# A change to a kernel

A Trainium2 kernel in Tile. Each change is traced through the code before it is run; then its result is given, and at the end why.

## The inputs

From the reference program:

~~~python
D_MODEL = 1024
BATCH = 1
SEQ = 4096
DEPTH = 1
CHUNK = 64
EPS = 1e-6
D_MIX = D_MODEL
A_WIDTH = D_MIX // 4
A_HEADS = 4
A_HEAD_DIM = A_WIDTH // A_HEADS
SGU_BLOCK = 128
B_WIDTH = D_MIX // 4
POOL_WINDOWS = (2, 4, 8, 16)
B_GROUPS = len(POOL_WINDOWS)
B_GROUP_DIM = B_WIDTH // B_GROUPS
C_WIDTH = D_MIX - A_WIDTH - B_WIDTH
C_HEADS = 8
C_HEAD_DIM = C_WIDTH // C_HEADS
CONV_WIDTH = 4
LRU_C = 8.0
SPLIT_SIZES = (A_WIDTH, A_WIDTH, A_WIDTH, B_WIDTH, B_WIDTH, C_WIDTH, C_WIDTH)
D_IN = sum(SPLIT_SIZES)
SPLIT_POINTS = tuple(int(v) for v in np.cumsum(SPLIT_SIZES)[:-1])
kernel_name = 'hybrid_sgu_pool_rglru_parallel_heads'
_drawn_inputs = setup_inputs
def setup_inputs(seed: int = 0) -> dict:
    key = jax.random.key(seed)
    ks = jax.random.split(key, 20)
    f32 = jnp.float32
    x = jax.random.normal(ks[0], (BATCH, SEQ, D_MODEL), f32)
    norm_g = 1.0 + 0.1 * jax.random.normal(ks[1], (DEPTH, D_MODEL), f32)
    w_in = jax.random.normal(ks[2], (DEPTH, D_MODEL, D_IN), f32) * D_MODEL ** -0.5
    sgu_norm_g = 1.0 + 0.1 * jax.random.normal(ks[3], (DEPTH, A_WIDTH), f32)
    sgu_w = jax.random.normal(ks[4], (DEPTH, A_HEADS, SGU_BLOCK, SGU_BLOCK), f32) * SGU_BLOCK ** -0.5
    sgu_b = 1.0 + 0.1 * jax.random.normal(ks[5], (DEPTH, A_HEADS, SGU_BLOCK), f32)
    pool_w = jax.random.normal(ks[6], (DEPTH, B_GROUPS, B_GROUP_DIM, B_GROUP_DIM), f32) * B_GROUP_DIM ** -0.5
    pool_b = 0.02 * jax.random.normal(ks[7], (DEPTH, B_WIDTH), f32)
    pool_scale = 1.0 + 0.1 * jax.random.normal(ks[8], (DEPTH, B_WIDTH), f32)
    conv_w = jax.random.normal(ks[9], (DEPTH, CONV_WIDTH, C_WIDTH), f32) * CONV_WIDTH ** -0.5
    conv_b = 0.02 * jax.random.normal(ks[10], (DEPTH, C_WIDTH), f32)
    lru_wa = jax.random.normal(ks[11], (DEPTH, C_HEADS, C_HEAD_DIM, C_HEAD_DIM), f32) * C_HEAD_DIM ** -0.5
    lru_ba = 0.02 * jax.random.normal(ks[12], (DEPTH, C_WIDTH), f32)
    lru_wx = jax.random.normal(ks[13], (DEPTH, C_HEADS, C_HEAD_DIM, C_HEAD_DIM), f32) * C_HEAD_DIM ** -0.5
    lru_bx = 0.02 * jax.random.normal(ks[14], (DEPTH, C_WIDTH), f32)
    u = jax.random.uniform(ks[15], (DEPTH, C_WIDTH), f32, 0.9, 0.999)
    a0 = u ** (1.0 / LRU_C)
    lru_lambda = jnp.log(a0) - jnp.log1p(-a0)
    branch_norm_g = 1.0 + 0.1 * jax.random.normal(ks[16], (DEPTH, D_MIX), f32)
    w_out = jax.random.normal(ks[17], (DEPTH, D_MIX, D_MODEL), f32) * D_MIX ** -0.5
    final_g = 1.0 + 0.1 * jax.random.normal(ks[18], (D_MODEL,), f32)
    return {'x': x, 'norm_g': norm_g, 'w_in': w_in, 'sgu_norm_g': sgu_norm_g, 'sgu_w': sgu_w,
            'sgu_b': sgu_b, 'pool_w': pool_w, 'pool_b': pool_b, 'pool_scale': pool_scale,
            'conv_w': conv_w, 'conv_b': conv_b, 'lru_wa': lru_wa, 'lru_ba': lru_ba,
            'lru_wx': lru_wx, 'lru_bx': lru_bx, 'lru_lambda': lru_lambda,
            'branch_norm_g': branch_norm_g, 'w_out': w_out, 'final_g': final_g}
def setup_inputs(seed=0):
    import zlib
    import numpy as np
    out = dict(_drawn_inputs(seed))
    spreads = {}
    factors = {'sgu_norm_g': 12.946, 'sgu_b': 10.163, 'pool_b': 7.492, 'lru_ba': 29.703, 'lru_bx': 26.156}
    for name, (base, spread) in spreads.items():
        noise = np.random.default_rng([zlib.crc32(name.encode()), seed]).standard_normal(out[name].shape)
        drawn = base * np.exp(spread * noise) if base else spread * noise
        out[name] = __import__('jax').numpy.asarray(drawn.astype(out[name].dtype))
    for name, factor in factors.items():
        out[name] = (out[name] * factor).astype(out[name].dtype)
    return out
~~~

## The kernel

This version passes the check below. Parts that the changes do not touch are left out, as marked.

~~~python
import math
from contextlib import ExitStack
import concourse.bass as bass
import concourse.tile as tile
from concourse import mybir
from concourse._compat import with_exitstack
from concourse.masks import make_identity
F16 = mybir.dt.float16
F32 = mybir.dt.float32
F32R = mybir.dt.float32r
I32 = mybir.dt.int32
AF = mybir.ActivationFunctionType
ALU = mybir.AluOpType
AX = mybir.AxisListType
P = 128
D = 1024
S = 4096
T = 512
NCH = S // T
KT = D // P
NB = T // P
EPS = 1e-6
WINDOWS = (2, 4, 8, 16)
NG, CW, CB, BA, BX, LAM, PB, PS, BG, INVW, WM, ICNT = 0, 8, 24, 28, 32, 36, 40, 42, 44, 52, 54, 56
SG = ICNT + 32
NPAR = SG + 2
U0, V0, AZ0, BX0, BZ0, CX0, CZ0 = 0, 256, 512, 768, 1024, 1280, 1792
GROUPS = (CX0, V0, U0, CX0 + 256, AZ0, CZ0, BX0, CZ0 + 256, BZ0)
BY_SUM = (V0, U0)
BY_SQUARES = (CZ0, CZ0 + 256, BZ0, AZ0)
GI = {c: i for i, c in enumerate(GROUPS)}
@with_exitstack
def hybrid_kernel(ctx, tc, xT, x, w_in, w_out, par, sgu_wT, sgu_b, pool_w, gates_w, final_g, out):
    nc = tc.nc
    V, A, G, PE = nc.vector, nc.scalar, nc.gpsimd, nc.tensor
    PSUM = bass.MemoryType.PSUM
    cst = ctx.enter_context(tc.tile_pool(name="cst", bufs=1))
    wts = ctx.enter_context(tc.tile_pool(name="wts", bufs=1))
    big = ctx.enter_context(tc.tile_pool(name="big", bufs=2))
    hp = ctx.enter_context(tc.tile_pool(name="hp", bufs=1))
    yp = ctx.enter_context(tc.tile_pool(name="yp", bufs=1))
    zp = ctx.enter_context(tc.tile_pool(name="zp", bufs=8))
    tmp = ctx.enter_context(tc.tile_pool(name="tmp", bufs=2))
    sml = ctx.enter_context(tc.tile_pool(name="sml", bufs=2))
    acc = ctx.enter_context(tc.tile_pool(name="acc", bufs=4, space=PSUM))
    aux = ctx.enter_context(tc.tile_pool(name="aux", bufs=4, space=PSUM))
    drm = ctx.enter_context(tc.tile_pool(name="drm", bufs=4, space=bass.MemoryType.DRAM))
    prm = cst.tile([P, NPAR], F32, name="prm")
    nc.sync.dma_start(out=prm, in_=par)
    def pc(c, n=1):
        return prm[:, c:c + n]
    means = cst.tile([P, 64], F32, name="means")
    G.memset(means[:, 0:32], 1.0 / 512)
    G.memset(means[:, 32:64], 1.0 / 256)
    mhalf = cst.tile([P, 12], F32, name="mhalf")
    V.memset(mhalf, -0.5)
    def exponent(dst, src):
        V.tensor_single_scalar(dst.bitcast(I32), src.bitcast(I32), 0x7F800000, op=ALU.bitwise_and)
    ones = cst.tile([P, P], F32, name="ones")
    V.memset(ones, 1.0)
    ident = cst.tile([P, P], F32, name="ident")
    make_identity(nc, ident)
    def col(name, n=1):
        return cst.tile([P, n], F32, name=name)
    def scr(name, n=1):
        return sml.tile([P, n], F32, name=name, bufs=2 if n < 3 else 1)
    def allmax(dst, src):
        maxima(src)(dst)
    def maxima(src):
        n = src.shape[-1]
        ps_ = aux.tile([P, T], F32, name="aux")
        PE.matmul(ps_[0:n, 0:P], src, ident, start=True, stop=True)
        mx = scr("amx")
        V.tensor_reduce(out=mx[0:n, 0:1], in_=ps_[0:n, 0:P], axis=AX.X, op=ALU.max)
        if n > 1:
            dg = scr("adg", n)
            V.tensor_scalar(out=dg[0:n, :], in0=ident[0:n, 0:n], scalar1=mx[0:n, 0:1], scalar2=None, op0=ALU.mult)
        else:
            dg = mx
        def spread(dst):
            PE.matmul(ps_[:, P:P + n], ones[0:n, :], dg[0:n, 0:n], start=True, stop=True)
            V.tensor_scalar_max(dst, ps_[:, P:P + n], 1e-30)
        return spread
    m = scr("wm")
    V.tensor_reduce(out=m, in_=pc(NG, 8), axis=AX.X, op=ALU.max, apply_absolute_value=True)
    ma = scr("wma")
    allmax(ma, m)
    eg = col("eg")
    exponent(eg, ma)
    ieg = scr("ws")
    V.reciprocal(out=ieg, in_=eg)
    gp = col("gp", 8)
    V.tensor_scalar(out=gp, in0=pc(NG, 8), scalar1=ieg, scalar2=512.0, op0=ALU.mult, op1=ALU.mult)
    WORK = {"t": 2, "th": 2, "a0": 1, "a1": 1, "tr": 1, "ti": 2, "cv": 1, "ext": 1, "ch": 2, "sq": 1, "Rx": 1}
    def work(shape, tag, dt=F32):
        return tmp.tile(shape, dt, name=tag, tag=tag, bufs=WORK[tag])
    def prep_first():
        xs = []
        ms = aux.tile([P, NB], F32, name="aux")
        for k in range(KT):
            xt = zp.tile([P, T], F32, name="hz")
            nc.sync.dma_start(out=xt, in_=xT[k * P:(k + 1) * P, 0:T])
            xs.append(xt)
            sq = work([P, T], ("a0", "a1", "t", "t", "ti", "ti", "a0", "a1")[k])
            A.activation(out=sq, in_=xt, func=AF.Square)
            for b in range(NB):
                PE.matmul(ms[:, b:b + 1], sq[:, b * P:(b + 1) * P], ones[:, 0:1], start=(k == 0 and b == 0), stop=(k == KT - 1 and b == NB - 1))
        load_group(0)
        rs = sml.tile([P, NB], F32, name="xrs")
        V.tensor_scalar(out=rs, in0=ms, scalar1=1.0 / D, scalar2=EPS, op0=ALU.mult, op1=ALU.add)
        G.tensor_tensor(out=rs, in0=rs, in1=mhalf[:, 0:NB], op=ALU.pow)
        rb = work([P, NB, P], "ti")
        R = aux.tile([P, T], F32, name="aux")
        for b in range(NB):
            V.tensor_scalar(out=rb[:, b, :], in0=ones, scalar1=rs[:, b:b + 1], scalar2=None, op0=ALU.mult)
            PE.matmul(R[:, b * P:(b + 1) * P], rb[:, b, :], ident, start=True, stop=True)
        h0 = wts.tile([P, 2, KT, T], F16, name="h0", tag="woh")
        for k, xt in enumerate(xs):
            hh, hl = h0[:, 0, k, :], h0[:, 1, k, :]
            V.scalar_tensor_tensor(out=xt, in0=xt, scalar=gp[:, k:k + 1], in1=R, op0=ALU.mult, op1=ALU.mult)
            behind.append(A.copy(out=hh, in_=xt).ins)
            behind.append((V if k % 2 else G).tensor_tensor(out=hl, in0=xt, in1=hh, op=ALU.subtract).ins)
        del behind[:-3]
        return [(h0[:, 0, k, :], h0[:, 1, k, :]) for k in range(KT)]
    def behind_last():
        return tc.issue_after(next(i for i in reversed(nc.cur_bb.bb.instructions) if i.engine == mybir.EngineType.Activation))
    stats = {}
    def stat_loads(n, bs):
        if n < NCH:
            for b in bs:
                xt = big.tile([P, D], F32, name="big")
                nc.sync.dma_start(out=xt, in_=x[n * T + b * P:n * T + (b + 1) * P, :])
                stats[b] = xt
    def stat_squares(n, bs):
        if n < NCH:
            if 0 in bs:
                stats["s"] = sml.tile([P, NB], F32, name="xssq")
            with behind_last():
                for b in bs:
                    A.activation(out=stats[b], in_=stats[b], func=AF.Square, accum_out=stats["s"][:, b:b + 1])
    def prep_stats(n):
        ssq = stats["s"]
        rs = sml.tile([P, NB], F32, name="xrs")
        V.tensor_scalar(out=rs, in0=ssq, scalar1=1.0 / D, scalar2=EPS, op0=ALU.mult, op1=ALU.add)
        G.tensor_tensor(out=rs, in0=rs, in1=mhalf[:, 0:NB], op=ALU.pow)
        rd = drm.tile([T], F32, name="rxd")
        nc.sync.dma_start(out=rd.rearrange("(b p) -> p b", p=P), in_=rs)
        R = work([P, T], "Rx")
        nc.sync.dma_start(out=R, in_=rd.partition_broadcast(P))
        return R
    hkeep = []
    def prep_h(n, R, ks=range(KT), hs=None):
        if not hkeep:
            for nm in ("hh", "hl"):
                hkeep.append(hp.tile([P, KT, T], F16, name=nm, tag=nm))
        hs = hs or []
# ... lines 157 to 165 left out
    group_dma, spare = {}, []
    wgh, wgl, ev, ev2 = [], [], col("ev", 9), col("ev2", 9)
    def load_group(g):
        open_group(g)()
    def open_group(g):
        c0 = GROUPS[g]
        m4 = sml.tile([P, 4], F32, name="wm4")
        if g == 2:
            spare.append(wts.tile([P, 2, KT, 256], F32, name="spare", tag="wol"))
        if g in (2, 3, 8):
            st = spare[0][:, g % 2, :, :]
        else:
            pool, tag = {0: (yp, "yl"), 1: (yp, "yh"), 4: (hp, "hh"), 5: (hp, "hl"), 6: (yp, "yl"), 7: (yp, "yh")}[g]
            st = pool.tile([P, KT, 256], F32, name=f"st{g}", tag=tag)
        hi = wts.tile([P, KT, 256], F16, name=f"wh{g}")
        for hf in range(2):
            t = st[:, 4 * hf:4 * hf + 4, :]
            group_dma[g] = nc.sync.dma_start(out=t, in_=w_in[hf * 512:(hf + 1) * 512, c0:c0 + 256].rearrange("(k p) c -> p k c", p=P))
            if c0 in BY_SUM:
                A.activation(out=hi[:, 4 * hf:4 * hf + 4, :], in_=t, func=AF.Abs, accum_out=m4[:, hf:hf + 1])
            elif c0 in BY_SQUARES:
                for i in range(2):
                    A.activation(out=hi[:, 4 * hf + 2 * i:4 * hf + 2 * i + 2, :], in_=t[:, 2 * i:2 * i + 2, :], func=AF.Square, accum_out=m4[:, 2 * hf + i:2 * hf + i + 1])
            else:
                V.tensor_reduce(out=m4[:, hf:hf + 1], in_=t, axis=AX.XY, op=ALU.max, apply_absolute_value=True)
        m = scr("wm")
        V.tensor_reduce(out=m, in_=m4[:, 0:4 if c0 in BY_SQUARES else 2], axis=AX.X, op=ALU.max)
        spread = maxima(m)
        lo = wts.tile([P, KT, 256], F16, name=f"wl{g}")
        wgh.append(hi)
        wgl.append(lo)
        def scale():
            ma = scr("wma")
            spread(ma)
            e = scr("we")
            up = 0
            if c0 in BY_SQUARES:
                V.tensor_scalar(out=e.bitcast(I32), in0=ma.bitcast(I32), scalar1=1, scalar2=0x7F800000, op0=ALU.logical_shift_right, op1=ALU.bitwise_and)
                up = 64
            else:
                exponent(e, ma)
            s = scr("ws")
            V.reciprocal(out=s, in_=e)
            V.tensor_scalar_mul(s, s, 2.0 ** (13 - up))
            V.tensor_scalar(out=ev[:, g:g + 1], in0=e, scalar1=eg, scalar2=2.0 ** (up - 22), op0=ALU.mult, op1=ALU.mult)
            V.tensor_scalar_mul(ev2[:, g:g + 1], ev[:, g:g + 1], 0.5)
            for hf in range(2):
                sl = slice(hf * 4, hf * 4 + 4)
                A.mul(out=hi[:, sl, :], in_=st[:, sl, :], mul=s)
                V.scalar_tensor_tensor(out=lo[:, sl, :], in0=st[:, sl, :], scalar=s, in1=hi[:, sl, :], op0=ALU.mult, op1=ALU.subtract)
        return scale
    def evc(c):
        g = GI[c]
        return ev[:, g:g + 1]
    behind = []
    hs = prep_first()
    later = ExitStack()
    for i in behind:
        later.enter_context(tc.issue_after(i))
    load_group(1)
    def stacked_weights(src, hi, lo, e):
        n = src.shape[1]
        w = big.tile([P, n, P], F32, name="gw", tag="big")
        nc.sync.dma_start(out=w, in_=src)
        m = scr("wm")
        V.tensor_reduce(out=m, in_=w, axis=AX.XY, op=ALU.max, apply_absolute_value=True)
        ma = scr("wma")
        allmax(ma, m)
        exponent(e, ma)
        g = scr("ws")
        V.reciprocal(out=g, in_=e)
        V.tensor_scalar_mul(g, g, 2.0 ** 13)
        A.mul(out=w, in_=w, mul=g)
        G.memset(hi, 0.0)
        G.memset(lo, 0.0)
        for q in range(2):
            h = slice(64 * q, 64 * q + 64)
            A.copy(out=hi[h, :, h], in_=w[h, :, h])
            G.tensor_tensor(out=lo[h, :, h], in0=w[h, :, h], in1=hi[h, :, h], op=ALU.subtract)
    cvw, cvb, isc, gsc = col("cvw", 16), col("cvb", 4), col("isc", 2), col("gsc", 2)
    gh = cst.tile([P, 8, P], F16, name="gh")
    gl = cst.tile([P, 8, P], F16, name="gl")
    ge = col("ge")
    stacked_weights(gates_w, gh, gl, ge)
    hb = col("hb", 8)
    V.tensor_scalar_mul(hb, pc(BA, 8), 0.5)
    def conv_scale(q):
        sl = slice(2 * q, 2 * q + 2)
        w8 = cvw[:, 8 * q:8 * q + 8]
        V.tensor_scalar(out=w8, in0=pc(CW + 8 * q, 8), scalar1=evc(CX0 + 256 * q), scalar2=2.0 ** 20, op0=ALU.mult, op1=ALU.mult)
        mc = scr("we", 2)
        V.tensor_reduce(out=mc, in_=w8.rearrange("p (j k) -> p j k", k=4), axis=AX.X, op=ALU.add, apply_absolute_value=True)
        ab = scr("ab", 2)
        V.scalar_tensor_tensor(out=ab, in0=pc(CB + 2 * q, 2), scalar=-1.0, in1=pc(CB + 2 * q, 2), op0=ALU.mult, op1=ALU.max)
        V.scalar_tensor_tensor(out=mc, in0=mc, scalar=2.0 ** 14, in1=ab, op0=ALU.mult, op1=ALU.add)
        mc1 = scr("wm")
        V.tensor_reduce(out=mc1, in_=mc, axis=AX.X, op=ALU.max)
        mc2 = scr("wma")
        allmax(mc2, mc1)
        ic = isc[:, q:q + 1]
        exponent(ic, mc2)
        V.tensor_scalar_mul(ic, ic, 2.0 ** -14)
        sc = scr("ws")
        V.reciprocal(out=sc, in_=ic)
        V.tensor_scalar(out=w8, in0=w8, scalar1=sc, scalar2=None, op0=ALU.mult)
        V.tensor_scalar(out=cvb[:, sl], in0=pc(CB + 2 * q, 2), scalar1=sc, scalar2=None, op0=ALU.mult)
        V.tensor_scalar(out=gsc[:, q:q + 1], in0=ge, scalar1=ic, scalar2=2.0 ** -14, op0=ALU.mult, op1=ALU.mult)
    spt = work([P, 36], "a1")
    nl = spt[:, 0:4]
    V.tensor_scalar_mul(nl, pc(LAM, 4), -1.0)
    na = spt[:, 4:8]
    V.tensor_tensor(out=na, in0=nl, in1=pc(LAM, 4), op=ALU.min)
    eb = spt[:, 8:12]
    V.memset(eb, math.e)
    ex = spt[:, 12:16]
    G.tensor_tensor(out=ex, in0=eb, in1=na, op=ALU.pow)
    den = spt[:, 16:20]
    V.tensor_scalar_add(den, ex, 2.0)
    V.reciprocal(out=den, in_=den)
    ss = spt[:, 20:24]
    V.tensor_tensor(out=ss, in0=ex, in1=den, op=ALU.mult)
    s2_ = spt[:, 24:28]
    V.tensor_tensor(out=s2_, in0=ss, in1=ss, op=ALU.mult)
    at = spt[:, 28:32]
    V.memset(at, 1.0 / 17)
    for k in range(15, 0, -2):
        V.tensor_tensor(out=at, in0=at, in1=s2_, op=ALU.mult)
        V.tensor_scalar_add(at, at, 1.0 / k)
    V.tensor_tensor(out=at, in0=at, in1=ss, op=ALU.mult)
    V.tensor_scalar_max(nl, nl, 0.0)
    sp = spt[:, 32:36]
    V.scalar_tensor_tensor(out=sp, in0=at, scalar=2.0, in1=nl, op0=ALU.mult, op1=ALU.add)
    sp2 = col("sp2", 4)
    V.tensor_scalar_mul(sp2, sp, 2.0)
    spm4 = col("spm4", 4)
    V.tensor_scalar_mul(spm4, sp, -4.0)
    swT = cst.tile([P, 4, P], F32, name="swT")
    nc.sync.dma_start(out=swT, in_=sgu_wT)
    G.memset(swT[64:128, :, 0:64], 0.0)
    sbT = cst.tile([P, 2, P], F32, name="sbT")
    for h in range(4):
        nc.sync.dma_start(out=sbT[64 * (h % 2):64 * (h % 2) + 64, h // 2, :], in_=sgu_b[h, :].partition_broadcast(64))
    ph = cst.tile([P, 2, P], F16, name="ph")
    pl = cst.tile([P, 2, P], F16, name="pl")
    pe = col("pe")
    stacked_weights(pool_w, ph, pl, pe)
    pk = col("pk", 2)
    pb = col("pb", 2)
    V.tensor_tensor(out=pb, in0=pc(PB, 2), in1=pc(PS, 2), op=ALU.mult)
    def pool_scale():
        V.tensor_scalar(out=pk, in0=pc(PS, 2), scalar1=evc(BX0), scalar2=pe, op0=ALU.mult, op1=ALU.mult)
        V.tensor_scalar_mul(pk, pk, 2.0 ** 7)
    later.close()
    om = col("om", 8)
    eo, os_ = col("eo", 8), col("os", 8)
    wout = {}
    def out_extent(k):
        t = big.tile([P, D], F32, name="big")
        nc.sync.dma_start(out=t, in_=w_out[k * P:(k + 1) * P, :])
        A.activation(out=t, in_=t, func=AF.Abs, accum_out=om[:, k:k + 1])
    def load_out(k):
        if k == 0:
            wout["h"] = wts.tile([P, KT, D], F16, name="woh", tag="woh")
            wout["l"] = wts.tile([P, KT, D], F16, name="wol", tag="wol")
        t = big.tile([P, D], F32, name="big")
        nc.sync.dma_start(out=t, in_=w_out[k * P:(k + 1) * P, :])
        A.mul(out=wout["h"][:, k, :], in_=t, mul=os_[:, k:k + 1])
        V.scalar_tensor_tensor(out=wout["l"][:, k, :], in0=t, scalar=os_[:, k:k + 1], in1=wout["h"][:, k, :], op0=ALU.mult, op1=ALU.subtract)
    so, yc = col("so"), col("yc", 8)
    def y_scales():
        V.scalar_tensor_tensor(out=eo, in0=pc(BG, 8), scalar=-1.0, in1=pc(BG, 8), op0=ALU.mult, op1=ALU.max)
        V.tensor_tensor(out=om, in0=om, in1=eo, op=ALU.mult)
        allmax(os_, om)
        exponent(eo, os_)
        V.reciprocal(out=os_, in_=eo)
        V.scalar_tensor_tensor(out=os_, in0=os_, scalar=2.0 ** 13, in1=pc(BG, 8), op0=ALU.mult, op1=ALU.mult)
        evm = scr("wm")
        V.tensor_tensor(out=evm, in0=evc(CZ0), in1=evc(CZ0 + 256), op=ALU.max)
        V.tensor_tensor(out=evm, in0=evm, in1=evc(BZ0), op=ALU.max)
        V.tensor_tensor(out=evm, in0=evm, in1=evc(AZ0), op=ALU.max)
        ievm = scr("wma")
        V.reciprocal(out=ievm, in_=evm)
        eom = scr("ws")
        V.tensor_reduce(out=eom, in_=eo, axis=AX.X, op=ALU.max)
        ieom = scr("we")
        V.reciprocal(out=ieom, in_=eom)
        V.tensor_scalar(out=so, in0=eom, scalar1=evm, scalar2=2.0 ** 10, op0=ALU.mult, op1=ALU.mult)
        V.tensor_scalar(out=yc, in0=eo, scalar1=ieom, scalar2=ievm, op0=ALU.mult, op1=ALU.mult)
        for k in range(KT):
            zc = AZ0 if k < 2 else BZ0 if k < 4 else CZ0 + 256 * ((k - 4) // 2)
            V.tensor_scalar(out=yc[:, k:k + 1], in0=yc[:, k:k + 1], scalar1=evc(zc), scalar2=2.0 ** -24, op0=ALU.mult, op1=ALU.mult)
        for q in range(2):
            V.tensor_scalar(out=yc[:, 4 + 2 * q:6 + 2 * q], in0=yc[:, 4 + 2 * q:6 + 2 * q], scalar1=isc[:, q:q + 1], scalar2=None, op0=ALU.mult)
    fg = cst.tile([P, D], F32, name="fg")
    nc.sync.dma_start(out=fg, in_=final_g.partition_broadcast(P))
    chist = cst.tile([P, 4, 3], F32, name="chist")
    V.memset(chist, 0.0)
    bhist = cst.tile([P, 2, 15], F32, name="bhist")
    V.memset(bhist, 0.0)
    hlast = cst.tile([P, 4], F32, name="hlast")
    V.memset(hlast, 0.0)
    def project(hs, c):
        g, o = GI[c // 256 * 256], c % 256
        p_ = acc.tile([P, T], F32, name="acc")
        i = 0
        for k in range(KT):
            hh, hl = hs[k]
            for w, h in ((wgh, hh), (wgh, hl), (wgl, hh)):
                PE.matmul(p_, w[g][:, k, o:o + P], h, start=(i == 0), stop=(i == 3 * KT - 1))
                i += 1
        return p_
    def per_head(dst, wh, wl, x2):
        xh, xl = x2[:, 0, :], x2[:, 1, :]
        PE.matmul(dst, wh, xh, start=True, stop=False)
        PE.matmul(dst, wl, xh, start=False, stop=False)
        PE.matmul(dst, wh, xl, start=False, stop=True)
    def squares(ts, scale, s, first=True):
        for i, t in enumerate(ts):
            if first and i == 0:
                A.activation(out=s, in_=t, func=AF.Square, scale=scale)
            else:
                q = work([P, T], "th")
                A.activation(out=q, in_=t, func=AF.Square, scale=scale)
                G.tensor_tensor(out=s, in0=s, in1=q, op=ALU.add)
        return s
    def rms_row(ps_, i, s):
        PE.matmul(ps_[32 * i:32 * i + 32, :], means[:, 32 * min(i, 1):32 * min(i, 1) + 32], s, start=True, stop=True)
    def rms_rows(sqs, ps_=None):
        if ps_ is None:
            ps_ = aux.tile([P, T], F32, name="aux")
# ... lines 396 to 398 left out
        A.copy(out=rows, in_=ps_[0:96, :])
        d1 = drm.tile([3, T], F32, name="d1")
        nc.sync.dma_start(out=d1, in_=rows[0:65:32, :])
        q = sml.tile([P, 3, NB], F32, name="q")
        nc.sync.dma_start(out=q, in_=d1.rearrange("r (p b) -> p r b", b=NB))
        V.tensor_scalar(out=q, in0=q, scalar1=EPS, scalar2=None, op0=ALU.add)
        G.tensor_tensor(out=q, in0=q, in1=mhalf.rearrange("p (r b) -> p r b", b=NB), op=ALU.pow)
        d2 = drm.tile([3, T], F32, name="d2")
        nc.sync.dma_start(out=d2.rearrange("r (p b) -> p r b", b=NB), in_=q)
        Rs = []
        for i in range(3):
            R = work([P, T], "ti")
# ... lines 411 to 413 left out
    def scale_y(z, k, R):
        V.scalar_tensor_tensor(out=z, in0=z, scalar=yc[:, k:k + 1], in1=R, op0=ALU.mult, op1=ALU.mult)
    held = {}
    def gated(y):
        th, y = held.pop(y.tensor.name)
        V.tensor_tensor(out=y, in0=y, in1=th, op=ALU.mult)
    def gate(hs, c, y, hold=None):
        p_ = project(hs, c)
        g = GI[c // 256 * 256]
        th = work([P, T], "th")
        A.activation(out=th, in_=p_, func=AF.Tanh, scale=ev2[:, g:g + 1])
        V.scalar_tensor_tensor(out=th, in0=th, scalar=1.0, in1=p_, op0=ALU.add, op1=ALU.mult)
        held[y.tensor.name] = th, y
        if hold:
            hold()
        else:
            gated(y)
    def halves(v):
        x2 = work([P, 2, T], "ch", F16)
        A.copy(out=x2[:, 0, :], in_=v)
        G.tensor_tensor(out=x2[:, 1, :], in0=v, in1=x2[:, 0, :], op=ALU.subtract)
        return x2
    def c_conv(hs, j, scale):
        p_ = project(hs, CX0 + P * j)
        if scale:
            conv_scale(j // 2)
        ext = work([P, T + 16], "ext")
        V.tensor_copy(out=ext[:, 0:3], in_=chist[:, j, :])
        A.mul(out=ext[:, 3:T + 3], in_=p_, mul=2.0 ** -20)
        V.tensor_copy(out=chist[:, j, :], in_=ext[:, T:T + 3])
        cv = work([P, T], "cv")
        V.tensor_scalar(out=cv, in0=ext[:, 0:T], scalar1=cvw[:, 4 * j:4 * j + 1], scalar2=cvb[:, j:j + 1], op0=ALU.mult, op1=ALU.add)
        for k in range(1, 4):
            V.scalar_tensor_tensor(out=cv, in0=ext[:, k:k + T], scalar=cvw[:, 4 * j + k:4 * j + k + 1], in1=cv, op0=ALU.mult, op1=ALU.add)
        return cv, halves(cv)
    def c_gates(j, conv, p2):
        cv, x2 = conv
        pr = aux.tile([P, T], F32, name="aux")
        per_head(pr, gh[:, j, :], gl[:, j, :], x2)
        pi = aux.tile([P, T], F32, name="aux")
        per_head(pi, gh[:, 4 + j, :], gl[:, 4 + j, :], x2)
        r_, i_, a_ = p2[:, j % 2, :], work([P, T], "ti"), work([P, T + 16], f"a{j % 2}")
        a_ = a_[:, 0:T]
        gq = gsc[:, j // 2:j // 2 + 1]
        A.activation(out=r_, in_=pr, func=AF.Tanh, scale=gq, bias=hb[:, j:j + 1])
        A.activation(out=i_, in_=pi, func=AF.Tanh, scale=gq, bias=hb[:, 4 + j:5 + j])
        A.activation(out=a_, in_=r_, func=AF.Exp, scale=spm4[:, j:j + 1], bias=spm4[:, j:j + 1])
        A.activation(out=r_, in_=r_, func=AF.Tanh, scale=sp2[:, j:j + 1], bias=sp2[:, j:j + 1])
        V.scalar_tensor_tensor(out=i_, in0=i_, scalar=1.0, in1=cv, op0=ALU.add, op1=ALU.mult)
        V.scalar_tensor_tensor(out=a_, in0=a_, scalar=1.0, in1=r_, op0=ALU.add, op1=ALU.mult)
        G.tensor_scalar(out=a_, in0=a_, scalar1=-1.0, scalar2=1.0, op0=ALU.mult, op1=ALU.add)
        V.scalar_tensor_tensor(out=i_, in0=a_, scalar=1.0, in1=i_, op0=ALU.add, op1=ALU.mult)
        return a_, i_
    def c_scan(jj, parts, p2):
        A.activation(out=p2, in_=p2, func=AF.Sqrt, scale=0.25)
        hcs = []
        for i, (a_, q_) in enumerate(parts):
            j = 2 * jj + i
            V.tensor_tensor(out=q_, in0=q_, in1=p2[:, i, :], op=ALU.mult)
            h = zp.tile([P, T], F32, name="hz")
            V.tensor_tensor_scan(out=h, data0=a_, data1=q_, initial=hlast[:, j:j + 1], op0=ALU.mult, op1=ALU.add)
            V.tensor_copy(out=hlast[:, j:j + 1], in_=h[:, T - 1:T])
            hcs.append(h)
        return hcs
    H = 15
    def b_window(n, hs, j):
        p_ = project(hs, BX0 + P * j)
        bx = work([P, T + 16], "ext")
        V.tensor_copy(out=bx[:, 0:H], in_=bhist[:, j, :])
        A.mul(out=bx[:, H:T + H], in_=p_, mul=2.0 ** -20)
        V.tensor_copy(out=bhist[:, j, :], in_=bx[:, T:T + H])
# ... lines 485 to 495 left out
        if n == 0:
            head = sml.tile([P, 16], F32, name="head", bufs=1)
            V.tensor_tensor(out=head, in0=s[:, H:H + 16], in1=pc(ICNT + 16 * j, 16), op=ALU.mult)
            V.tensor_tensor(out=head, in0=head, in1=bx[:, H:H + 16], op=ALU.subtract)
        pf = bx[:, H:T + H]
        V.scalar_tensor_tensor(out=pf, in0=s[:, H:T + H], scalar=pc(INVW + j), in1=pf, op0=ALU.mult, op1=ALU.subtract)
        if n == 0:
            V.tensor_copy(out=pf[:, 0:16], in_=head)
        return halves(pf)
    def b_mix(j, parts):
        py = aux.tile([P, T], F32, name="aux")
        per_head(py, ph[:, j, :], pl[:, j, :], parts)
        y = zp.tile([P, T], F32, name="hz")
        A.activation(out=y, in_=py, func=AF.Identity, scale=pk[:, j:j + 1], bias=pb[:, j:j + 1])
        return y
    def a_values(n, hs, b2):
        g = GI[V0]
        ssq = sml.tile([P, 2], F32, name="vssq")
        p_ = acc.tile([P, 2, 256], F32, name="acc")
        vn = work([P, 2, 256], "th")
        for b1 in range(2):
            b = 2 * b2 + b1
            i = 0
            for k in range(KT):
                hh, hl = hs[k]
                for h, w in ((hh, wgh), (hl, wgh), (hh, wgl)):
                    PE.matmul(p_[:, b1, :], h[:, b * P:(b + 1) * P], w[g][:, k, :], start=(i == 0), stop=(i == 3 * KT - 1))
                    i += 1
        for b1 in range(2):
            A.activation(out=vn[:, b1, :], in_=p_[:, b1, :], func=AF.Square, scale=evc(V0), accum_out=ssq[:, b1:b1 + 1])
        V.tensor_scalar(out=ssq, in0=ssq, scalar1=1.0 / 256, scalar2=EPS, op0=ALU.mult, op1=ALU.add)
        G.tensor_tensor(out=ssq, in0=ssq, in1=mhalf[:, 0:2], op=ALU.pow)
        V.tensor_scalar(out=ssq, in0=ssq, scalar1=evc(V0), scalar2=None, op0=ALU.mult)
        for b1 in range(2):
            V.tensor_scalar(out=vn[:, b1, :], in0=p_[:, b1, :], scalar1=ssq[:, b1:b1 + 1], scalar2=None, op0=ALU.mult)
        return vn
    def a_mix(vn, j):
        ps_ = aux.tile([P, NB, P], F32, name="aux")
        for b in range(NB):
            for q in range(2):
                h = 2 * j + q
                PE.matmul(ps_[64 * q:64 * q + 64, b, :], vn[b // 2][:, b % 2, 64 * h:64 * h + 64], swT[:, h, :], start=True, stop=True)
        y = zp.tile([P, T], F32, name="hz")
        V.scalar_tensor_tensor(out=y.rearrange("p (b t) -> p b t", b=NB), in0=ps_, scalar=pc(SG + j), in1=sbT[:, j, :].unsqueeze(1).broadcast_to([P, NB, P]), op0=ALU.mult, op1=ALU.add)
        return y
    def a_gate(p_, y):
        V.scalar_tensor_tensor(out=y, in0=p_, scalar=evc(U0), in1=y, op0=ALU.mult, op1=ALU.mult)
    def scaled(zs, Rc, Rb, Ra):
# ... lines 544 to 546 left out
    rx = {}
    def mix(n, hs, prev):
        opened = []
        def weights(g, f=None):
            if n == 0:
                if opened:
                    opened.pop()()
                if f:
                    f()
                if g is not None:
                    opened.append(open_group(g))
        zs, y = prev if prev else (None, None)
        def parts(*ks):
            if n:
                for k in ks:
                    ypart(zs, y, k)
        def extents(*ks):
            if n == 0:
                with behind_last(), tc.issue_after(group_dma[8].ins):
                    for k in ks:
                        out_extent(k)
        def outs(*ks):
            if n == 1:
                with behind_last():
                    for k in ks:
                        load_out(k)
        c0 = c_conv(hs, 0, n == 0)
        if n > 1:
            y = ytiles(False)
            parts(4, 5)
        v0 = a_values(n, hs, 0)
        if n == 1:
            y_scales()
            scaled(zs[0], *zs[1])
            zs, y = zs[0], ytiles(False)
            parts(4, 5)
        weights(2)
        v1 = a_values(n, hs, 1)
        weights(3)
        p2 = work([P, 2, T], "tr")
        t0 = c_gates(0, c0, p2)
        outs(0, 1)
        parts(6, 7)
        c1 = c_conv(hs, 1, False)
        weights(4)
        a_u0 = project(hs, U0)
        parts(2, 3)
        ya = [a_mix((v0, v1), 0), a_mix((v0, v1), 1)]
        a_gate(a_u0, ya[0])
        parts(0, 1)
        c2 = c_conv(hs, 2, n == 0)
        t1 = c_gates(1, c1, p2)
        outs(2, 3)
        weights(5)
        a_gate(project(hs, U0 + P), ya[1])
        hc = c_scan(0, (t0, t1), p2)
        sqc = squares(hc, isc[:, 0:1], work([P, T], "sq"))
        sqa = squares(ya, 1.0, work([P, T], "Rx"))
        c3 = c_conv(hs, 3, False)
        weights(6)
        p2 = work([P, 2, T], "tr")
        t2 = c_gates(2, c2, p2)
        outs(4, 5)
        gate(hs, AZ0, ya[0])
        outs(6, 7)
        weights(7)
        gate(hs, AZ0 + P, ya[1])
        ps_ = aux.tile([P, T], F32, name="aux")
        rms_row(ps_, 2, sqa)
        gate(hs, CZ0, hc[0])
        weights(8)
        nxt = None
        late = tc.issue_after(group_dma[8].ins) if n == 0 else ExitStack()
        with late:
            stat_loads(n + 1, (0, 1))
        stat_squares(n + 1, (0, 1))
        t3 = c_gates(3, c3, p2)
        late = tc.issue_after(group_dma[8].ins) if n == 0 else ExitStack()
        with late:
            stat_loads(n + 1, (2, 3))
        gate(hs, CZ0 + P, hc[1])
        stat_squares(n + 1, (2, 3))
        if n + 1 < NCH:
            rx[n + 1] = prep_stats(n + 1)
        weights(None, pool_scale)
        hc += c_scan(1, (t2, t3), p2)
        squares(hc[2:], isc[:, 1:2], sqc, first=False)
        b0 = b_window(n, hs, 0)
        b1 = b_window(n, hs, 1)
        if n == 0:
            with tc.issue_after(group_dma[8].ins):
                nxt = prep_h(1, rx[1])
        gate(hs, CZ0 + 2 * P, hc[2])
        extents(0, 1)
        gate(hs, CZ0 + 3 * P, hc[3])
        extents(2, 3)
        yb = [b_mix(0, b0)]
        gate(hs, BZ0, yb[0], hold=lambda: yb.append(b_mix(1, b1)))
        sqb = squares(yb, 1.0, work([P, T + 16], "a1")[:, 0:T])
        gated(yb[0])
        extents(4, 5)
        gate(hs, BZ0 + P, yb[1])
        extents(6, 7)
        zs = ya + yb + hc
# ... lines 651 to 665 left out
    YORDER = (4, 5, 6, 7, 2, 3, 0, 1)
    def ytiles(last):
        if last:
            return [[t[:, k, :] for k in range(KT)] for t in hkeep]
        ts = [yp.tile([P, KT, T], F16, name=nm, tag=nm) for nm in ("yh", "yl")]
        return [[t[:, k, :] for k in range(KT)] for t in ts]
    def ypart(zs, y, k):
        A.copy(out=y[0][k], in_=zs[k])
        G.tensor_tensor(out=y[1][k], in0=zs[k], in1=y[0][k], op=ALU.subtract)
    def output(n, ys, blocks=range(NB)):
        taken = []
        for b in blocks:
            rows = slice(n * T + b * P, n * T + (b + 1) * P)
            xt = big.tile([P, D], F32, name="big")
            nc.sync.dma_start(out=xt, in_=x[rows, :])
            ssq = sml.tile([P, 2], F32, name="ossq")
            for c in range(2):
                po = acc.tile([P, 512], F32, name="out", tag="acc")
                i = 0
                yh, yl = ys
                for k in (4, 5, 6, 7, 2, 3, 0, 1):
                    for y, w in ((yh, wout["h"]), (yl, wout["h"]), (yh, wout["l"])):
                        PE.matmul(po, y[k][:, b * P:(b + 1) * P], w[:, k, c * 512:(c + 1) * 512], start=(i == 0), stop=(i == 3 * KT - 1))
                        i += 1
                xc = xt[:, c * 512:(c + 1) * 512]
                taken.append(V.scalar_tensor_tensor(out=xc, in0=po, scalar=so, in1=xc, op0=ALU.mult, op1=ALU.add))
                junk = work([P, T], "ch", F16)
                A.activation(out=junk, in_=xc, func=AF.Square, accum_out=ssq[:, c:c + 1])
            rs = sml.tile([P, 1], F32, name="ors")
            V.tensor_scalar(out=rs, in0=ssq[:, 0:1], scalar1=ssq[:, 1:2], scalar2=1.0 / D, op0=ALU.add, op1=ALU.mult)
            V.tensor_scalar(out=rs, in0=rs, scalar1=EPS, scalar2=None, op0=ALU.add)
            G.tensor_tensor(out=rs, in0=rs, in1=mhalf[:, 0:1], op=ALU.pow)
            for c in range(2):
                cs = slice(c * 512, (c + 1) * 512)
                V.scalar_tensor_tensor(out=xt[:, cs], in0=xt[:, cs], scalar=rs, in1=fg[:, cs], op0=ALU.mult, op1=ALU.mult)
                if n == NCH - 1 and b == NB - 1:
                    nc.sync.dma_start(out=out[rows, cs], in_=xt[:, cs])
            if n < NCH - 1 or b < NB - 1:
                nc.sync.dma_start(out=out[rows, :], in_=xt)
        return taken
    prev = None
    with tc.manual_schedule(engines={mybir.EngineType.PE}):
        for n in range(NCH):
            prev, hs = mix(n, hs, prev)
        output(NCH - 1, prev[1])
def kernel(x, norm_g, w_in, sgu_norm_g, sgu_w, sgu_b, pool_w, pool_b, pool_scale, conv_w, conv_b,
           lru_wa, lru_ba, lru_wx, lru_bx, lru_lambda, branch_norm_g, w_out, final_g):
    import numpy as np
# ... lines 714 to 716 left out
    def cols(a):
        return np.asarray(a).reshape(-1, P).T
    invw = np.zeros((P, 2), f)
    icnt = np.zeros((P, 32), f)
    for g, w in enumerate(WINDOWS):
        rows = slice(64 * (g % 2), 64 * (g % 2) + 64)
        invw[rows, g // 2] = 1.0 / w
        for t in range(16):
# ... lines 725 to 748 left out
    args = [nc.dram_tensor(k, a.shape, mybir.dt.from_np(a.dtype), kind="ExternalInput").ap() for k, a in arrays.items()]
    args.append(nc.dram_tensor("out_0", (S, D), F32, kind="ExternalOutput").ap())
# ... lines 751 to 755 left out
~~~

## The check

Each version is built for the chip and then run in the instruction-level simulator with its race detector on. The run must end, and the outputs must be finite and agree with the reference within bounds. A version can fail by a data race, a semaphore race, a deadlock, NaN or inf, wrong values, a read of memory that it has not written, or a refusal by the build. The simulator fills memory that was never written with NaN and refuses most reads of bytes that still belong to an earlier tile. Tile gives a tile its slot at its first write; tiles of one tag take their slots in the order in which the code first writes them, while other ready work may be reordered; a deadlock over slots is found when the kernel is built. The race detector takes semaphore waits and drains, with what follows from them, as order. Queue order serves between TensorE's matmuls and transposes, except in the row-tile case below; on another engine it does not order a compute instruction's write after an earlier compute instruction's read, whatever the distance. It also counts as data races, when nothing orders them, two engines on one PSUM bank and 32-partition quadrant, reads included; two matmuls from different row tiles of one tiling mode into one bank and quadrant; and two Pool instructions in which different Q7 cores both read or both write the same 16 partitions, the cores being counted from each operand's start partition. A wait on an engine's compute instruction covers its earlier compute instructions. Most reads of SBUF or PSUM bytes last written under another tensor's name are refused, padding included.

## Change 1, to the kernel above

~~~diff
--- before.py
+++ after.py
@@ -27,7 +27,7 @@
 U0, V0, AZ0, BX0, BZ0, CX0, CZ0 = 0, 256, 512, 768, 1024, 1280, 1792
 GROUPS = (CX0, V0, U0, CX0 + 256, AZ0, CZ0, BX0, CZ0 + 256, BZ0)
 BY_SUM = (V0, U0)
-BY_SQUARES = (CZ0, CZ0 + 256, BZ0, AZ0)
+BY_SQUARES = (CX0, CZ0, CZ0 + 256, BZ0, AZ0)
 GI = {c: i for i, c in enumerate(GROUPS)}
 @with_exitstack
 def hybrid_kernel(ctx, tc, xT, x, w_in, w_out, par, sgu_wT, sgu_b, pool_w, gates_w, final_g, out):
@@ -95,20 +95,23 @@
     def work(shape, tag, dt=F32):
         return tmp.tile(shape, dt, name=tag, tag=tag, bufs=WORK[tag])
     def prep_first():
-        xs = []
-        ms = aux.tile([P, NB], F32, name="aux")
+        xs, sums = [], []
         for k in range(KT):
             xt = zp.tile([P, T], F32, name="hz")
             nc.sync.dma_start(out=xt, in_=xT[k * P:(k + 1) * P, 0:T])
             xs.append(xt)
-            sq = work([P, T], ("a0", "a1", "t", "t", "ti", "ti", "a0", "a1")[k])
+            sq = work([P, T], ("a0", "t", "t", "ti", "ti", "a1", "t", "t")[k])
             A.activation(out=sq, in_=xt, func=AF.Square)
-            for b in range(NB):
-                PE.matmul(ms[:, b:b + 1], sq[:, b * P:(b + 1) * P], ones[:, 0:1], start=(k == 0 and b == 0), stop=(k == KT - 1 and b == NB - 1))
-        load_group(0)
+            sums.append(sq)
+            if k:
+                V.tensor_tensor(out=sums[0], in0=sums[0], in1=sq, op=ALU.add)
+        ms = aux.tile([P, NB], F32, name="aux")
+        for b in range(NB):
+            PE.matmul(ms[:, b:b + 1], sums[0][:, b * P:(b + 1) * P], ones[:, 0:1], start=True, stop=True)
         rs = sml.tile([P, NB], F32, name="xrs")
         V.tensor_scalar(out=rs, in0=ms, scalar1=1.0 / D, scalar2=EPS, op0=ALU.mult, op1=ALU.add)
         G.tensor_tensor(out=rs, in0=rs, in1=mhalf[:, 0:NB], op=ALU.pow)
+        open_group(0)()
         rb = work([P, NB, P], "ti")
         R = aux.tile([P, T], F32, name="aux")
         for b in range(NB):
@@ -119,11 +122,11 @@
             hh, hl = h0[:, 0, k, :], h0[:, 1, k, :]
             V.scalar_tensor_tensor(out=xt, in0=xt, scalar=gp[:, k:k + 1], in1=R, op0=ALU.mult, op1=ALU.mult)
             behind.append(A.copy(out=hh, in_=xt).ins)
-            behind.append((V if k % 2 else G).tensor_tensor(out=hl, in0=xt, in1=hh, op=ALU.subtract).ins)
+            behind.append((V if k > 4 else G).tensor_tensor(out=hl, in0=xt, in1=hh, op=ALU.subtract).ins)
         del behind[:-3]
         return [(h0[:, 0, k, :], h0[:, 1, k, :]) for k in range(KT)]
-    def behind_last():
-        return tc.issue_after(next(i for i in reversed(nc.cur_bb.bb.instructions) if i.engine == mybir.EngineType.Activation))
+    def behind_last(engine=mybir.EngineType.Activation):
+        return tc.issue_after(next(i for i in reversed(nc.cur_bb.bb.instructions) if i.engine == engine))
     stats = {}
     def stat_loads(n, bs):
         if n < NCH:
@@ -218,35 +221,37 @@
         g = GI[c]
         return ev[:, g:g + 1]
     behind = []
+    ctx.enter_context(tc.manual_schedule(engines={mybir.EngineType.PE}))
     hs = prep_first()
     later = ExitStack()
     for i in behind:
         later.enter_context(tc.issue_after(i))
-    load_group(1)
     def stacked_weights(src, hi, lo, e):
         n = src.shape[1]
         w = big.tile([P, n, P], F32, name="gw", tag="big")
         nc.sync.dma_start(out=w, in_=src)
         m = scr("wm")
         V.tensor_reduce(out=m, in_=w, axis=AX.XY, op=ALU.max, apply_absolute_value=True)
-        ma = scr("wma")
-        allmax(ma, m)
-        exponent(e, ma)
-        g = scr("ws")
-        V.reciprocal(out=g, in_=e)
-        V.tensor_scalar_mul(g, g, 2.0 ** 13)
-        A.mul(out=w, in_=w, mul=g)
-        G.memset(hi, 0.0)
-        G.memset(lo, 0.0)
-        for q in range(2):
-            h = slice(64 * q, 64 * q + 64)
-            A.copy(out=hi[h, :, h], in_=w[h, :, h])
-            G.tensor_tensor(out=lo[h, :, h], in0=w[h, :, h], in1=hi[h, :, h], op=ALU.subtract)
+        spread = maxima(m)
+        def finish():
+            ma = scr("wma")
+            spread(ma)
+            exponent(e, ma)
+            g = scr("ws")
+            V.reciprocal(out=g, in_=e)
+            V.tensor_scalar_mul(g, g, 2.0 ** 13)
+            A.mul(out=w, in_=w, mul=g)
+            G.memset(hi, 0.0)
+            G.memset(lo, 0.0)
+            for q in range(2):
+                h = slice(64 * q, 64 * q + 64)
+                A.copy(out=hi[h, :, h], in_=w[h, :, h])
+                G.tensor_tensor(out=lo[h, :, h], in0=w[h, :, h], in1=hi[h, :, h], op=ALU.subtract)
+        return finish
     cvw, cvb, isc, gsc = col("cvw", 16), col("cvb", 4), col("isc", 2), col("gsc", 2)
     gh = cst.tile([P, 8, P], F16, name="gh")
     gl = cst.tile([P, 8, P], F16, name="gl")
     ge = col("ge")
-    stacked_weights(gates_w, gh, gl, ge)
     hb = col("hb", 8)
     V.tensor_scalar_mul(hb, pc(BA, 8), 0.5)
     def conv_scale(q):
@@ -260,45 +265,48 @@
         V.scalar_tensor_tensor(out=mc, in0=mc, scalar=2.0 ** 14, in1=ab, op0=ALU.mult, op1=ALU.add)
         mc1 = scr("wm")
         V.tensor_reduce(out=mc1, in_=mc, axis=AX.X, op=ALU.max)
-        mc2 = scr("wma")
-        allmax(mc2, mc1)
-        ic = isc[:, q:q + 1]
-        exponent(ic, mc2)
-        V.tensor_scalar_mul(ic, ic, 2.0 ** -14)
-        sc = scr("ws")
-        V.reciprocal(out=sc, in_=ic)
-        V.tensor_scalar(out=w8, in0=w8, scalar1=sc, scalar2=None, op0=ALU.mult)
-        V.tensor_scalar(out=cvb[:, sl], in0=pc(CB + 2 * q, 2), scalar1=sc, scalar2=None, op0=ALU.mult)
-        V.tensor_scalar(out=gsc[:, q:q + 1], in0=ge, scalar1=ic, scalar2=2.0 ** -14, op0=ALU.mult, op1=ALU.mult)
-    spt = work([P, 36], "a1")
-    nl = spt[:, 0:4]
-    V.tensor_scalar_mul(nl, pc(LAM, 4), -1.0)
-    na = spt[:, 4:8]
-    V.tensor_tensor(out=na, in0=nl, in1=pc(LAM, 4), op=ALU.min)
-    eb = spt[:, 8:12]
-    V.memset(eb, math.e)
-    ex = spt[:, 12:16]
-    G.tensor_tensor(out=ex, in0=eb, in1=na, op=ALU.pow)
-    den = spt[:, 16:20]
-    V.tensor_scalar_add(den, ex, 2.0)
-    V.reciprocal(out=den, in_=den)
-    ss = spt[:, 20:24]
-    V.tensor_tensor(out=ss, in0=ex, in1=den, op=ALU.mult)
-    s2_ = spt[:, 24:28]
-    V.tensor_tensor(out=s2_, in0=ss, in1=ss, op=ALU.mult)
-    at = spt[:, 28:32]
-    V.memset(at, 1.0 / 17)
-    for k in range(15, 0, -2):
-        V.tensor_tensor(out=at, in0=at, in1=s2_, op=ALU.mult)
-        V.tensor_scalar_add(at, at, 1.0 / k)
-    V.tensor_tensor(out=at, in0=at, in1=ss, op=ALU.mult)
-    V.tensor_scalar_max(nl, nl, 0.0)
-    sp = spt[:, 32:36]
-    V.scalar_tensor_tensor(out=sp, in0=at, scalar=2.0, in1=nl, op0=ALU.mult, op1=ALU.add)
-    sp2 = col("sp2", 4)
-    V.tensor_scalar_mul(sp2, sp, 2.0)
-    spm4 = col("spm4", 4)
-    V.tensor_scalar_mul(spm4, sp, -4.0)
+        spread = maxima(mc1)
+        def finish():
+            mc2 = scr("wma")
+            spread(mc2)
+            ic = isc[:, q:q + 1]
+            exponent(ic, mc2)
+            V.tensor_scalar_mul(ic, ic, 2.0 ** -14)
+            sc = scr("ws")
+            V.reciprocal(out=sc, in_=ic)
+            V.tensor_scalar(out=w8, in0=w8, scalar1=sc, scalar2=None, op0=ALU.mult)
+            V.tensor_scalar(out=cvb[:, sl], in0=pc(CB + 2 * q, 2), scalar1=sc, scalar2=None, op0=ALU.mult)
+            V.tensor_scalar(out=gsc[:, q:q + 1], in0=ge, scalar1=ic, scalar2=2.0 ** -14, op0=ALU.mult, op1=ALU.mult)
+        return finish
+    sp2, spm4 = col("sp2", 4), col("spm4", 4)
+    def decay():
+        spt = work([P, 36], "a1")
+        nl = spt[:, 0:4]
+        V.tensor_scalar_mul(nl, pc(LAM, 4), -1.0)
+        na = spt[:, 4:8]
+        V.tensor_tensor(out=na, in0=nl, in1=pc(LAM, 4), op=ALU.min)
+        eb = spt[:, 8:12]
+        V.memset(eb, math.e)
+        ex = spt[:, 12:16]
+        G.tensor_tensor(out=ex, in0=eb, in1=na, op=ALU.pow)
+        den = spt[:, 16:20]
+        V.tensor_scalar_add(den, ex, 2.0)
+        V.reciprocal(out=den, in_=den)
+        ss = spt[:, 20:24]
+        V.tensor_tensor(out=ss, in0=ex, in1=den, op=ALU.mult)
+        s2_ = spt[:, 24:28]
+        V.tensor_tensor(out=s2_, in0=ss, in1=ss, op=ALU.mult)
+        at = spt[:, 28:32]
+        V.memset(at, 1.0 / 17)
+        for k in range(15, 0, -2):
+            V.tensor_tensor(out=at, in0=at, in1=s2_, op=ALU.mult)
+            V.tensor_scalar_add(at, at, 1.0 / k)
+        V.tensor_tensor(out=at, in0=at, in1=ss, op=ALU.mult)
+        V.tensor_scalar_max(nl, nl, 0.0)
+        sp = spt[:, 32:36]
+        V.scalar_tensor_tensor(out=sp, in0=at, scalar=2.0, in1=nl, op0=ALU.mult, op1=ALU.add)
+        V.tensor_scalar_mul(sp2, sp, 2.0)
+        V.tensor_scalar_mul(spm4, sp, -4.0)
     swT = cst.tile([P, 4, P], F32, name="swT")
     nc.sync.dma_start(out=swT, in_=sgu_wT)
     G.memset(swT[64:128, :, 0:64], 0.0)
@@ -308,7 +316,6 @@
     ph = cst.tile([P, 2, P], F16, name="ph")
     pl = cst.tile([P, 2, P], F16, name="pl")
     pe = col("pe")
-    stacked_weights(pool_w, ph, pl, pe)
     pk = col("pk", 2)
     pb = col("pb", 2)
     V.tensor_tensor(out=pb, in0=pc(PB, 2), in1=pc(PS, 2), op=ALU.mult)
@@ -364,21 +371,25 @@
     V.memset(bhist, 0.0)
     hlast = cst.tile([P, 4], F32, name="hlast")
     V.memset(hlast, 0.0)
-    def project(hs, c):
+    def project(hs, c, mid=None, low_last=False):
         g, o = GI[c // 256 * 256], c % 256
         p_ = acc.tile([P, T], F32, name="acc")
-        i = 0
-        for k in range(KT):
-            hh, hl = hs[k]
-            for w, h in ((wgh, hh), (wgh, hl), (wgl, hh)):
-                PE.matmul(p_, w[g][:, k, o:o + P], h, start=(i == 0), stop=(i == 3 * KT - 1))
-                i += 1
+        if low_last:
+            order = [(w, 0, k) for k in range(KT) for w in (wgh, wgl)] + [(wgh, 1, k) for k in range(KT)]
+        else:
+            order = [(w, h, k) for k in range(KT) for w, h in ((wgh, 0), (wgh, 1), (wgl, 0))]
+        for i, (w, h, k) in enumerate(order):
+            if i == 6 and mid:
+                mid()
+            PE.matmul(p_, w[g][:, k, o:o + P], hs[k][h], start=(i == 0), stop=(i == len(order) - 1))
         return p_
-    def per_head(dst, wh, wl, x2):
+    def per_head(x2, *dsts):
         xh, xl = x2[:, 0, :], x2[:, 1, :]
-        PE.matmul(dst, wh, xh, start=True, stop=False)
-        PE.matmul(dst, wl, xh, start=False, stop=False)
-        PE.matmul(dst, wh, xl, start=False, stop=True)
+        for dst, wh, wl in dsts:
+            PE.matmul(dst, wh, xh, start=True, stop=False)
+            PE.matmul(dst, wl, xh, start=False, stop=False)
+        for dst, wh, wl in dsts:
+            PE.matmul(dst, wh, xl, start=False, stop=True)
     def squares(ts, scale, s, first=True):
         for i, t in enumerate(ts):
             if first and i == 0:
@@ -433,10 +444,7 @@
         A.copy(out=x2[:, 0, :], in_=v)
         G.tensor_tensor(out=x2[:, 1, :], in0=v, in1=x2[:, 0, :], op=ALU.subtract)
         return x2
-    def c_conv(hs, j, scale):
-        p_ = project(hs, CX0 + P * j)
-        if scale:
-            conv_scale(j // 2)
+    def c_conv(p_, j):
         ext = work([P, T + 16], "ext")
         V.tensor_copy(out=ext[:, 0:3], in_=chist[:, j, :])
         A.mul(out=ext[:, 3:T + 3], in_=p_, mul=2.0 ** -20)
@@ -449,9 +457,8 @@
     def c_gates(j, conv, p2):
         cv, x2 = conv
         pr = aux.tile([P, T], F32, name="aux")
-        per_head(pr, gh[:, j, :], gl[:, j, :], x2)
         pi = aux.tile([P, T], F32, name="aux")
-        per_head(pi, gh[:, 4 + j, :], gl[:, 4 + j, :], x2)
+        per_head(x2, (pr, gh[:, j, :], gl[:, j, :]), (pi, gh[:, 4 + j, :], gl[:, 4 + j, :]))
         r_, i_, a_ = p2[:, j % 2, :], work([P, T], "ti"), work([P, T + 16], f"a{j % 2}")
         a_ = a_[:, 0:T]
         gq = gsc[:, j // 2:j // 2 + 1]
@@ -504,7 +511,7 @@
         return halves(pf)
     def b_mix(j, parts):
         py = aux.tile([P, T], F32, name="aux")
-        per_head(py, ph[:, j, :], pl[:, j, :], parts)
+        per_head(parts, (py, ph[:, j, :], pl[:, j, :]))
         y = zp.tile([P, T], F32, name="hz")
         A.activation(out=y, in_=py, func=AF.Identity, scale=pk[:, j:j + 1], bias=pb[:, j:j + 1])
         return y
@@ -570,7 +577,16 @@
                 with behind_last():
                     for k in ks:
                         load_out(k)
-        c0 = c_conv(hs, 0, n == 0)
+        def some(*fs):
+            return lambda: [f() for f in fs]
+        if n:
+            c0 = c_conv(project(hs, CX0), 0)
+        else:
+            a_c0 = project(hs, CX0, low_last=True)
+            fs = some(open_group(1), stacked_weights(gates_w, gh, gl, ge), conv_scale(0))
+            a_c1 = project(hs, CX0 + P, fs)
+            c0 = c_conv(a_c0, 0)
+            decay()
         if n > 1:
             y = ytiles(False)
             parts(4, 5)
@@ -583,26 +599,37 @@
         weights(2)
         v1 = a_values(n, hs, 1)
         weights(3)
+        if n == 0:
+            fp = stacked_weights(pool_w, ph, pl, pe)
         p2 = work([P, 2, T], "tr")
         t0 = c_gates(0, c0, p2)
         outs(0, 1)
         parts(6, 7)
-        c1 = c_conv(hs, 1, False)
+        c1 = c_conv(project(hs, CX0 + P) if n else a_c1, 1)
         weights(4)
+        if n == 0:
+            fp()
         a_u0 = project(hs, U0)
         parts(2, 3)
         ya = [a_mix((v0, v1), 0), a_mix((v0, v1), 1)]
         a_gate(a_u0, ya[0])
         parts(0, 1)
-        c2 = c_conv(hs, 2, n == 0)
-        t1 = c_gates(1, c1, p2)
+        a_c2 = project(hs, CX0 + 256)
+        if n:
+            c2 = c_conv(a_c2, 2)
+            t1 = c_gates(1, c1, p2)
+        else:
+            fs = conv_scale(1)
+            t1 = c_gates(1, c1, p2)
+            fs()
+            c2 = c_conv(a_c2, 2)
         outs(2, 3)
         weights(5)
         a_gate(project(hs, U0 + P), ya[1])
         hc = c_scan(0, (t0, t1), p2)
         sqc = squares(hc, isc[:, 0:1], work([P, T], "sq"))
         sqa = squares(ya, 1.0, work([P, T], "Rx"))
-        c3 = c_conv(hs, 3, False)
+        c3 = c_conv(project(hs, CX0 + 384), 3)
         weights(6)
         p2 = work([P, 2, T], "tr")
         t2 = c_gates(2, c2, p2)
@@ -611,22 +638,30 @@
         outs(6, 7)
         weights(7)
         gate(hs, AZ0 + P, ya[1])
+        weights(8)
+        if n == 0:
+            with tc.issue_after(group_dma[8].ins):
+                stat_loads(1, (0, 1))
+            stat_squares(1, (0, 1))
         ps_ = aux.tile([P, T], F32, name="aux")
         rms_row(ps_, 2, sqa)
         gate(hs, CZ0, hc[0])
-        weights(8)
+        if n == 0:
+            with tc.issue_after(group_dma[8].ins):
+                stat_loads(1, (2, 3))
+            stat_squares(1, (2, 3))
+            rx[1] = prep_stats(1)
         nxt = None
-        late = tc.issue_after(group_dma[8].ins) if n == 0 else ExitStack()
-        with late:
+        if n:
             stat_loads(n + 1, (0, 1))
-        stat_squares(n + 1, (0, 1))
+            stat_squares(n + 1, (0, 1))
         t3 = c_gates(3, c3, p2)
-        late = tc.issue_after(group_dma[8].ins) if n == 0 else ExitStack()
-        with late:
+        if n:
             stat_loads(n + 1, (2, 3))
         gate(hs, CZ0 + P, hc[1])
-        stat_squares(n + 1, (2, 3))
-        if n + 1 < NCH:
+        if n:
+            stat_squares(n + 1, (2, 3))
+        if 1 < n + 1 < NCH:
             rx[n + 1] = prep_stats(n + 1)
         weights(None, pool_scale)
         hc += c_scan(1, (t2, t3), p2)
@@ -634,7 +669,7 @@
         b0 = b_window(n, hs, 0)
         b1 = b_window(n, hs, 1)
         if n == 0:
-            with tc.issue_after(group_dma[8].ins):
+            with tc.issue_after(group_dma[8].ins), behind_last(mybir.EngineType.DVE):
                 nxt = prep_h(1, rx[1])
         gate(hs, CZ0 + 2 * P, hc[2])
         extents(0, 1)
@@ -704,10 +739,9 @@
                 nc.sync.dma_start(out=out[rows, :], in_=xt)
         return taken
     prev = None
-    with tc.manual_schedule(engines={mybir.EngineType.PE}):
-        for n in range(NCH):
-            prev, hs = mix(n, hs, prev)
-        output(NCH - 1, prev[1])
+    for n in range(NCH):
+        prev, hs = mix(n, hs, prev)
+    output(NCH - 1, prev[1])
 def kernel(x, norm_g, w_in, sgu_norm_g, sgu_w, sgu_b, pool_w, pool_b, pool_scale, conv_w, conv_b,
            lru_wa, lru_ba, lru_wx, lru_bx, lru_lambda, branch_norm_g, w_out, final_g):
     import numpy as np
~~~

### Trace

1. The hunks, in order.
- `BY_SQUARES` gains CX0: group 0 takes the sum-of-squares path (`wm4`, `up = 64`).
- `prep_first`: squares added on V into `sums[0]` (tag a0); `ms` gets 4 single matmuls; `open_group(0)()` follows the first pow; low halves go to G for k<=4, V for k=5..7; `behind_last` takes an engine.
- PE manual schedule now starts before `prep_first`; `load_group(1)` leaves.
- `stacked_weights` and `conv_scale` split into a maxima part and `finish`; `decay` becomes a function using tag a1.
- `project` gets `mid` and `low_last`; `per_head` interleaves pr and pi; `c_conv` takes p_.
- `mix`: at n=0 new opening order, pool weights as `fp`, `conv_scale(1)` around t1, `weights(8)`, stats and `prep_stats(1)` earlier; `prep_h` behind the last DVE instruction.

2. Group 0 scaling. `m4[:, 2*hf+i]` for hf, i in 0..1 fills columns 0..3, and the reduce reads `0:4`, so all are written. `e` is the bits shifted right by 1 and masked: about 2^(x/2-64) for a sum near 2^x, undone by `up = 64` in both `s` and `ev`. One partial sum covers 512 weights of variance 1/1024, near 0.5, so its root is near 0.7. No weight on that partition exceeds the root of its sum, so hi stays near 2^14 at most, inside fp16. `conv_scale(0)` uses the same `evc(CX0)`. Values agree.

3. `prep_first` slots. Tags by k: a0, t, t, ti, ti, a1, t, t. Does k=6 collide with a live t? t has 2 slots; k=1 is released by `V.tensor_tensor(out=sums[0], in0=sums[0], in1=sq` at k=1, and k=7 likewise by k=2. a0 stays live until the four matmuls. `rb` takes a ti slot freed by the add at k=3. `ms[:, b]` with start=True four times: the Trainium skill's PSUM page says first_mm clears bits over the bank, not data, and nothing accumulates here, so the earlier columns survive. Total of squares over k=0..7 is unchanged.

4. PE order in the prologue, now fixed: ms, max g0, spread g0, R, the `a_c0` matmuls. Spread g0 needs amx from V after the DMA into yl; R needs `rb`, which needs `rs`. Nothing earlier in the list needs something later. `behind` keeps sub6 (V), copy7 (A), sub7 (V): edges only, all traced already.

5. The opening at n=0. Arguments of `some(...)` run first: max g1, max gates, max cs0, then `project` issues 6 matmuls and `mid()` runs three finishes. Three maxima are open, yet amx has `bufs=2`. Does cs0's amx reduce wait for ever? It needs g1's amx, released by spread g1. In PE order, spread g1 comes after max cs0 and the 6 matmuls, none of which reads amx; it reads g1's own. So: spread g1, amx free, cs0's reduce on V, spread cs0. V is not under the manual schedule, so the unready reduce does not hold back g1's V work. No cycle.

6. Neighbouring tags there. wm: g1, gates, mc1; mc1 needs g1's wm, freed by max g1, which is earlier in PE order. `we`: g0's e, mc, g1's e; the third needs g0's, finished. wma: g1, gates, cs0, each freed inside its own finish. aux: ms, g0, R, g1, gates, cs0; ms, g0 and R are dead after V reads them, so 3 are open of 4. The gates finish writes `ge` before cs0's finish reads it into `gsc`.

7. `mid` interrupts `a_c1`'s accumulation group: the spreads write aux tiles, different banks, so no bits of `p_` are cleared. `low_last`: 16 terms hi/lo weights by high h, then 8 hi by low, the same 24 products; start at i=0, stop at 23. `hs[k][h]` indexes the tuples that `prep_first` returns; `prep_h` is partly left out, though its items were already unpacked as pairs.

8. `per_head` interleaving makes pr and pi live together, since pr's last matmul follows pi's first four. Count aux at each c_gates for n=0. t0: g3 (opened by `weights(3)`), fp, pr, pi = 4. t1: g4, cs1, pr, pi = 4; the a_mix tiles die when V writes y. t2: g6, pr, pi = 3. t3: g8, `ps_`, pr, pi = 4. Never 5. For n>0 there are no groups: ps_, pr, pi = 3 at most. Exactly full, not beyond.

9. Then `weights(4)`: pops g3 (spread, V read, slot free), then max g4, then `fp()`. Max g4 needs g3's or pr's slot; both are released by earlier work. amx: g3, fp, g4, with g3 freed before g4. In t1's stretch amx holds g4 and cs1, two. `weights(5)` pops g4 after `fs()`.

10. acc with a_c1 held until after t0: a_c1, v0, v1 = 3, then a_u0 reuses a_c0's slot, freed by `A.mul` in `c_conv(a_c0, 0)`. a_c2 takes a_c1's or v's. th: v0, v1 fill both slots until a_mix, with no gate between. At n=0, t1 precedes c2, so cv frees before c2's first write. For n>0 the order is project, c_conv, c_gates as before.

11. Definitions before use. `sp2`, `spm4` are written by `decay()` before t0; its a1 tile dies before t1's a1. `cvw`, `cvb`, `gsc`, `isc` columns for q=0 come in cs0's finish, before `c_conv(a_c0, 0)`; q=1 in `fs()`, after `weights(4)` wrote ev column 3. `ph`, `pl`, `pe` come in `fp()`, before `pool_scale` and `b_mix`. `wgh` is appended 0, 1, 2.. still.

12. Stats at n=0. `weights(8)` precedes `group_dma[8]`. big has 2 slots: gates w and pool w are dead after `fp()`; loads 0,1 are squared before loads 2,3 are written. `prep_stats(1)` takes Rx (1 slot) after `rms_row(ps_, 2, sqa)` in code, so sqa's reader comes first. `1 < n + 1 < NCH` prevents a second call at n=0; n=1..6 still calls it; n=7 does not.

13. `prep_h` behind the last DVE instruction, in b_window(1). Could that instruction wait on `prep_h`? It needs ext (freed by b0's halves) and the two ch slots (c3's freed by t3); the printed lines show no need of hkeep. b_window's and prep_h's middles are left out.

14. Forecast: no fault found. The riskiest places are the third amx in the opening, closed by `spread` of g1 standing ahead of cs0's in PE order, and the exactly full aux pool at t0, t1 and t3, closed by the counts of 4. The remaining doubt is a slot deadlock hidden in unseen lines. A pass is expected.

Verdict before the run: it passes the check (chance of passing: 83 in 100).

### Result

The version passed the check. It also gave the right result on a Trainium2 chip.

## Why change 1 passed

A near version read memory that it had not written, or went out of bounds:

~~~text
RuntimeError: Attempt to read data for sbuf tensor ge_238 (id: 53) accessed memory that's uninitialized
~~~

From that version to this one (the hunks that bear on the fault; 4 others are left out):

~~~diff
--- before.py
+++ after.py
@@ -584,5 +584,5 @@
         else:
             a_c0 = project(hs, CX0, low_last=True)
-            fs = some(open_group(1), conv_scale(0), stacked_weights(gates_w, gh, gl, ge))
+            fs = some(open_group(1), stacked_weights(gates_w, gh, gl, ge), conv_scale(0))
             a_c1 = project(hs, CX0 + P, fs)
             c0 = c_conv(a_c0, 0)
~~~

The easiest break was the order of the three finishes at the opening. `ge` is written only in the finish of `stacked_weights`, by `exponent(e, ma)`, and read in the finish of `conv_scale`, by `in0=ge` in the write of `gsc`. `some(...)` calls the finishes in argument order. The line `fs = some(open_group(1), stacked_weights(gates_w, gh, gl, ge), conv_scale(0))` therefore writes `ge` before `gsc` reads it.

In the near version the list was `open_group(1), conv_scale(0), stacked_weights(gates_w, gh, gl, ge)`. The finish of `conv_scale(0)` was then traced before that of `stacked_weights` and read `ge` while no earlier instruction had written it. Tile derives dependencies from traced accesses, so a later write cannot feed an earlier read. The message names tensor `ge_238` as uninitialized, which fits that hunk. It is the only hunk printed; the 4 left out are marked as not bearing on the fault.

The other tight place, the new slot use, holds by count: at most 4 `aux` tiles at t0, t1 and t3, and spread of group 1 ahead of spread of the convolution scale in TensorE's order.

The trace in hindsight. The forecast was right. Step 6 decided it: "The gates finish writes `ge` before cs0's finish reads it into `gsc`"; step 14 nevertheless named `amx` and the `aux` count as riskiest.

Step 4 stands: the last three entries of `behind` are sub6 (V), copy7 (A) and sub7 (V), all traced already. Step 12 stands: `1 < n + 1 < NCH` with `NCH` 8 gives n=1 to 6. The recount of `aux` in step 8 gives 4, 4, 3, 4, as written. Step 8 is false in "pr's last matmul follows pi's first four": each destination gets three matmuls in `per_head`, and pr's last follows four matmuls in all, of which two are pi's; the two tiles are still live together, so the counts hold. Step 13 is false in that the last DVE instruction needs "the two ch slots": at n=0 it is `V.tensor_copy(out=pf[:, 0:16], in_=head)`, traced before the `halves` of b1, so it depends on a `ch` slot through the `halves` of b0, not through the `halves` of b1. Neither slip changes the forecast.

Steps 7 and 13 rested on left-out parts of `prep_h` and `b_window`; the pass settles the slot-deadlock doubt of step 14.

To carry over. When a setup routine is split into an early part and a deferred finish, list for each deferred finish the tiles that it reads and check that the finish writing them is called earlier in the code.
